# Transformer block: attention, convolution and recurrent mixers, then gated feed-forward

A Trainium2 kernel in Tile, and a series of changes to it. Each change is traced through the code, then its result is given.

The kernel takes 256 tokens of width 2048 through normalised mixer projections, stick-breaking attention, a gated convolution, a linear recurrence, an output projection, and a gated feed-forward with residuals. Each operand of the streamed weight matmuls is split into a rounded part `hi` and a remainder `lo`, and `product` sums three TensorE matmuls for each 128-row half of a weight piece and token tile; weights stream in through `load`, `prep`, `take` and `release`. `block` runs the matmuls into an `acc` pair (four PSUM slots, so two pairs) and calls `side.slot()` once per weight piece. `Side` is host code: it steps generator jobs by rank against a VectorE and ScalarE budget of 1.6 per slot, capped at 2.9, so their instructions are emitted between the matmuls. PE, Activation and DVE keep the emitted order, `Shelf` lends 12 SBUF places and four PSUM banks, and Tile adds the waits between engines.

## The inputs

The reference program's inputs, by name, type and shape:

~~~text
x: float32 [1, 256, 2048]
w_in: float32 [1, 2048, 5120]
w_out: float32 [1, 2048, 2048]
g_pre_mix: float32 [1, 2048]
g_post_mix: float32 [1, 2048]
g_pre_ffn: float32 [1, 2048]
g_post_ffn: float32 [1, 2048]
g_attn_grp: float32 [1, 1024]
g_conv_grp: float32 [1, 512]
g_lru_grp: float32 [1, 512]
dw_conv_w: float32 [1, 31, 512]
dw_conv_b: float32 [1, 512]
conv_ln_g: float32 [1, 512]
conv_ln_b: float32 [1, 512]
lru_conv_w: float32 [1, 4, 512]
lru_conv_b: float32 [1, 512]
lru_w_a: float32 [1, 4, 128, 128]
lru_b_a: float32 [1, 512]
lru_w_i: float32 [1, 4, 128, 128]
lru_b_i: float32 [1, 512]
lru_lambda: float32 [1, 512]
w_gate: float32 [1, 2048, 5632]
w_up: float32 [1, 2048, 5632]
w_down: float32 [1, 5632, 2048]
~~~

## The kernel

This version passes the check below.

~~~python
from contextlib import ExitStack
import numpy as np
import concourse.bass as bass
import concourse.tile as tile
from concourse import mybir
from concourse._compat import with_exitstack
from concourse.masks import make_identity
F32 = mybir.dt.float32
F32R = mybir.dt.float32r
AF = mybir.ActivationFunctionType
ALU = mybir.AluOpType
ENG = mybir.EngineType
P = 128
D = 2048
S = 256
NT = S // P
KD = D // P
CB = 512
NH = 8
DH = 128
FF = 5632
NFB = FF // CB
NFK = FF // P
EPS = 1e-6
DW = 31
LW = 4
PAD = DW - 1
NZ = 3 * P
NEG = -1.0e30
NRAW = 4
NPARTS = 5
NEARLY = 4
NBUSY = 6
NSHELF = 12
PLACE = 4 * (LW - 1 + S)
PARAMS = (
    ("g_pre_mix", 16), ("g_pre_ffn", 16), ("g_attn_grp", 8), ("g_conv_grp", 4), ("g_lru_grp", 4), ("dw_conv_b", 4),
    ("conv_ln_g", 4), ("conv_ln_b", 4), ("lru_conv_b", 4), ("lru_b_a", 4), ("lru_b_i", 4),
    ("lru_lambda", 4), ("lru_conv_w", LW * 4), ("dw_conv_w", DW * 4),
)
POFF = {}
_o = 0
for _n, _w in PARAMS:
    POFF[_n] = _o
    _o += _w
NPAR = _o
QB, KB, VB, CVB, CGB, RXB, RYB = 0, 2, 4, 6, 7, 8, 9
WAIT = (0.0, 0.0, 0)
ONPE = (0.0, 0.0, 3)
SOON = (0.0, 0.0, 2)
class Side:
    RATE = (1.6, 1.6)
    MOST = 2.9
    def __init__(self):
        self.left = [0.0, 0.0]
        self.jobs = []
        self.n = 0
    def add(self, rank, gen):
        job = [rank, gen, next(gen), self.n]
        self.jobs.append(job)
        self.jobs.sort(key=lambda j: j[0])
        return job
    def slot(self):
        self.n += 1
        self.left = [min(left + rate, self.MOST) for left, rate in zip(self.left, self.RATE)]
        for job in list(self.jobs):
            while True:
                cost, apart = job[2][:2], job[2][2]
                if self.n < job[3] + apart or any(c and left <= 0 for c, left in zip(cost, self.left)):
                    break
                self.left = [left - c for left, c in zip(self.left, cost)]
                waits = job[2] is WAIT
                if not waits:
                    job[3] = self.n
                try:
                    job[2] = next(job[1])
                except StopIteration:
                    self.jobs.remove(job)
                    break
                if waits and job[2] is WAIT:
                    break
    def need(self, *jobs):
        n = self.n
        while any(j in self.jobs for j in jobs):
            self.slot()
            assert self.n < n + 500, [(j[1].__name__, j[2], j[1].gi_frame.f_lineno) for j in self.jobs]
class Shelf:
    def __init__(self, places):
        self.free = list(places)
        self.lent = []
    def lend(self, *args):
        place = self.free.pop(0)
        tile = place(*args)
        self.lent.append((tile, place))
        return tile
    def back(self, *tiles):
        for tile in tiles:
            n = next(n for n, (t, _) in enumerate(self.lent) if t is tile)
            self.free.append(self.lent.pop(n)[1])
@with_exitstack
def block_kernel(ctx, tc, xT, x_tok, params, w_in, w_out, w_gate, w_up, w_down, lru_w, g_post, g_post2, out):
    nc = tc.nc
    V, A, T, G = nc.vector, nc.scalar, nc.tensor, nc.gpsimd
    ctx.enter_context(tc.manual_schedule(engines={ENG.PE, ENG.Activation, ENG.DVE}))
    const = ctx.enter_context(tc.tile_pool(name="const", bufs=1))
    small = ctx.enter_context(tc.tile_pool(name="small", bufs=2))
    res = ctx.enter_context(tc.tile_pool(name="res", bufs=1))
    wp = ctx.enter_context(tc.tile_pool(name="wp", bufs=1))
    ps = ctx.enter_context(tc.tile_pool(name="ps", bufs=1, space=bass.MemoryType.PSUM))
    side = Side()
    banks = Shelf([lambda i=i: ps.tile([P, CB], F32, tag=f"bank{i}", name="bank") for i in range(4)])
    def acc_pair():
        return [ps.tile([P, CB], F32, tag="acc", name="acc", bufs=4) for _ in range(NT)]
    mixers = [RXB, CVB, CGB, RYB, QB, KB, QB + 1, KB + 1, VB, VB + 1]
    stream = [w_in[b, c] for b in mixers for c in range(8)]
    for cs in ((6, 7), (0, 1, 2, 3), (4, 5)):
        stream += [w_out[b, c] for b in range(4) for c in cs]
    for i in range(NFB):
        stream += [w_gate[i, c] for c in range(8)] + [w_up[i, c] for c in range(8)]
    stream += [w_down[b, c] for b in range(4) for c in range(NFK // 2)]
    gate0 = (len(mixers) + 4) * 8
    down0 = gate0 + NFB * 16
    early = range(gate0 + 1, gate0 + 1 + NEARLY)
    raws, parts = {}, {}
    at = {"load": 0, "prep": 0, "use": 0, "done": 0}
    def load(i, raw=None):
        raws[i] = wp.tile([P, 2, CB], F32, tag="raw", name="raw", bufs=NRAW) if raw is None else raw
        nc.sync.dma_start(out=raws[i], in_=stream[i])
    def prep(i, tiles=None):
        raw = raws.pop(i)
        hi, lo = tiles or (wp.tile([P, 2, CB], F32R, tag=n, name=n, bufs=NPARTS) for n in ("hi", "lo"))
        if gate0 <= i < down0:
            for kk in range(2):
                g = pv("g_pre_ffn", (i - gate0) % 8 * 2 + kk)
                A.activation(hi[:, kk, :], raw[:, kk, :], AF.Copy, scale=g)
                V.scalar_tensor_tensor(out=lo[:, kk, :], in0=raw[:, kk, :], scalar=g, in1=hi[:, kk, :].bitcast(F32),
                                       op0=ALU.mult, op1=ALU.subtract)
        else:
            A.copy(out=hi, in_=raw)
            V.tensor_tensor(out=lo, in0=raw, in1=hi.bitcast(F32), op=ALU.subtract)
        parts[i] = (hi, lo)
    def load_next():
        while at["load"] in early:
            at["load"] += 1
        if at["load"] < min(len(stream), at["prep"] + NRAW):
            load(at["load"])
            at["load"] += 1
    def top_up_one():
        i = at["prep"]
        if i == len(stream):
            return False
        if i not in early:
            if i - at["done"] - sum(at["done"] <= e < i for e in early) >= NPARTS:
                return False
            if at["load"] <= i:
                load_next()
            prep(i)
        at["prep"] += 1
        load_next()
        return True
    def top_up():
        while top_up_one():
            pass
    def take():
        i = at["use"]
        at["use"] = i + 1
        return parts.pop(i)
    def release():
        at["done"] += 1
        top_up()
    def product(acc, x, k, t, w, kk, first, last):
        ts = slice(t * P, (t + 1) * P)
        (xh, xl), (hi, lo) = x, w
        T.matmul(acc, xh(k)[:, ts], hi[:, kk, :], start=first, stop=False)
        T.matmul(acc, xh(k)[:, ts], lo[:, kk, :], start=False, stop=False)
        T.matmul(acc, xl(k)[:, ts], hi[:, kk, :], start=False, stop=last)
    def block(acc, x, ks, first=True, last=True):
        for n in range(0, len(ks), 2):
            w = take()
            for t in range(NT):
                for kk in range(2):
                    k = n + kk
                    product(acc[t], x, ks[k], t, w, kk, first and k == 0, last and k == len(ks) - 1)
            side.slot()
            release()
    def rows(ks, ws):
        return [(k, ws[n // 2], n % 2) for n, k in enumerate(ks)]
    def half(acc, x, t, part, first=False, last=False):
        for n, (k, w, kk) in enumerate(part):
            product(acc, x, k, t, w, kk, first and n == 0, last and n == len(part) - 1)
    par = const.tile([P, NPAR], F32, name="par")
    ident = const.tile([P, P], F32, name="ident")
    make_identity(nc, ident)
    ones = const.tile([P, P], F32, name="ones")
    G.memset(ones, 1.0)
    later = const.tile([P, P], F32, name="later")
    G.affine_select(out=later, in_=ones, pattern=[[-1, P]], compare_op=ALU.is_ge, fill=0.0, base=0, channel_multiplier=1)
    warm = const.tile([P, 1], F32, name="warm")
    tiny = const.tile([P, 1], F32, name="tiny")
    G.memset(tiny, 1e-30)
    rpre = const.tile([P, NT], F32, name="rpre")
    rlru = const.tile([P, NT], F32, name="rlru")
    rconv = const.tile([P, NT], F32, name="rconv")
    rattn = const.tile([P, NT], F32, name="rattn")
    rpost = const.tile([P, NT], F32, name="rpost")
    rffn = const.tile([P, NT], F32, name="rffn")
    rout = const.tile([P, NT], F32, name="rout")
    def pv(name, i):
        return par[:, POFF[name] + i:POFF[name] + i + 1]
    xt = res.tile([P, NT, D], F32, name="xt")
    def place(pool, tag, size=4 * S):
        def make(a=4, b=S, dtype=F32):
            t = pool.tile([P, size], dtype, tag=tag, name="w")
            return t[:, :a * b].rearrange("p (a b) -> p a b", a=a)
        return make
    mixa = tc.tile_pool(name="mixa", bufs=1)
    mixb = tc.tile_pool(name="mixb", bufs=1, side="right")
    workp = tc.tile_pool(name="workp", bufs=1)
    convp = tc.tile_pool(name="convp", bufs=1, side="right")
    mh, ml = [None] * 4, [None] * 4
    def mix_parts(pool, *groups):
        for i in groups:
            mh[i] = pool.tile([P, 4, S], F32R, name=f"mh{i}")
            ml[i] = pool.tile([P, 4, S], F32R, name=f"ml{i}")
    mix_parts(mixa.__enter__(), 2)
    work = workp.__enter__()
    shelf = Shelf([place(work, f"w{i}", PLACE) for i in range(NSHELF)])
    xs = ctx.enter_context(tc.tile_pool(name="xs", bufs=1, side="right"))
    xh, xl = ([place(xs, f"x{n}{i}")(4, S, F32R) for i in range(4)] for n in range(2))
    mix_parts(mixb.__enter__(), 0, 1, 3)
    conv = convp.__enter__()
    u = conv.tile([P, 4, PAD + S], F32, name="u")
    G.memset(u[:, :, :PAD], 0.0)
    def of(hi, lo):
        return tuple(lambda k, tiles=tiles: tiles[k // 4][:, k % 4, :] for tiles in (hi, lo))
    def toks(tile):
        return tile.rearrange("p a b -> p (a b)").rearrange("p (t c) -> p t c", t=NT)
    def rsqrt_steps(dst, ss, scale, shape):
        v, y, e = (small.tile(shape, F32, tag=f"rs{n}{shape[1]}", name="rs") for n in range(3))
        def before():
            V.tensor_scalar(out=v, in0=ss, scalar1=scale, scalar2=EPS, op0=ALU.mult, op1=ALU.add)
        def root():
            A.activation(y, v, AF.Sqrt)
        def after():
            V.reciprocal(y, y)
            V.tensor_tensor(out=e, in0=y, in1=y, op=ALU.mult)
            V.tensor_tensor(out=e, in0=e, in1=v, op=ALU.mult)
            V.tensor_scalar(out=e, in0=e, scalar1=-0.5, scalar2=1.5, op0=ALU.mult, op1=ALU.add)
            V.tensor_tensor(out=dst, in0=y, in1=e, op=ALU.mult)
        return before, root, after
    def rsqrt_now(dst, ss, scale, shape):
        for f in rsqrt_steps(dst, ss, scale, shape):
            f()
    def rsqrt_job(dst, ss, scale, shape, done=None):
        before, root, after = rsqrt_steps(dst, ss, scale, shape)
        yield 0.1, 0.3, 1
        before()
        if done is not None:
            done()
        root()
        yield 0.5, 0, 1
        after()
    def squares(dst, src):
        for j in range(4):
            junk = small.tile([P, CB], F32, tag="junk", name="junk", bufs=1)
            A.activation(junk, src[:, j * CB:(j + 1) * CB], AF.Square, accum_out=dst[:, j:j + 1])
    def load_x(raw, k, n):
        nc.sync.dma_start(out=raw[:, k % 4:k % 4 + n, :], in_=xT[:, k:k + n, :])
    def split_x(raw, ks):
        for k in ks:
            i, j, g = k // 4, k % 4, pv("g_pre_mix", k)
            if k == 0:
                V.tensor_scalar(out=xh[i][:, j, :], in0=raw[:, j, :], scalar1=g, scalar2=None, op0=ALU.mult)
            else:
                A.activation(xh[i][:, j, :], raw[:, j, :], AF.Copy, scale=g)
            V.scalar_tensor_tensor(out=xl[i][:, j, :], in0=raw[:, j, :], scalar=g, in1=xh[i][:, j, :].bitcast(F32),
                                   op0=ALU.mult, op1=ALU.subtract)
    def scaled(dst, acc, func=AF.Copy):
        for t in range(NT):
            A.activation(dst[:, t, :], acc[t], func, scale=rpre[:, t:t + 1])
    def transposes(src, t):
        b = banks.lend()
        for c in range(4):
            T.transpose(out=b[:, c * P:(c + 1) * P], in_=src[:, t, c * P:(c + 1) * P], identity=ident)
        return b
    def channels_job(src, dst, pad=0):
        tps = []
        yield ONPE
        while len(banks.free) < NT:
            yield WAIT
        for t in range(NT):
            tps.append(transposes(toks(src), t))
        shelf.back(src)
        yield 0, 0.96, 1
        for t in range(NT):
            A.copy(out=dst[:, :, pad + t * P:pad + (t + 1) * P], in_=tps[t].rearrange("p (c t) -> p c t", c=4))
        banks.back(*tps)
    def lend_job(n=1):
        while len(shelf.free) < n:
            yield WAIT
    st = {}
    def to_channels_job(name, acc, pad=0):
        yield from lend_job(2)
        tok, dst = shelf.lend(), shelf.lend(4, pad + S)
        if pad:
            G.memset(dst[:, :, :pad], 0.0)
        yield 0, 1.14, 1
        scaled(toks(tok), acc)
        yield from channels_job(tok, dst, pad)
        st[name] = dst
    def to_tokens_job(name, acc):
        yield from lend_job()
        v = shelf.lend()
        yield 0, 1.14, 1
        scaled(toks(v), acc)
        st[name] = v
    def gate_job(name, acc):
        yield from lend_job()
        sg = shelf.lend()
        yield 0, 1.14, 1
        scaled(toks(sg), acc, AF.Sigmoid)
        cv = st.pop("cv")
        yield 1.13, 0, 1
        V.tensor_tensor(out=sg, in0=sg, in1=cv, op=ALU.mult)
        shelf.back(cv)
        yield from channels_job(sg, u, PAD)
        st[name] = u
    def gelu_job(name, acc):
        yield from lend_job(2)
        y, g = shelf.lend(), shelf.lend()
        yield 0, 1.14, 1
        scaled(toks(y), acc)
        yield 0, 1.14, 0
        scaled(toks(g), acc, AF.Square)
        c = float(np.sqrt(2.0 / np.pi))
        yield 1.8, 0, 1
        V.tensor_scalar(out=g, in0=g, scalar1=c * 0.044715, scalar2=c, op0=ALU.mult, op1=ALU.add)
        V.tensor_tensor(out=g, in0=g, in1=y, op=ALU.mult)
        yield 0, 0.95, 1
        A.activation(g, g, AF.Tanh)
        yield 1.2, 0, 1
        V.scalar_tensor_tensor(out=g, in0=g, scalar=1.0, in1=y, op0=ALU.add, op1=ALU.mult)
        yield from channels_job(g, y)
        st[name] = y
    def fold(src):
        V.tensor_tensor(out=src[:, 0:2, :], in0=src[:, 0:2, :], in1=src[:, 2:4, :], op=ALU.add)
        V.tensor_tensor(out=src[:, 0, :], in0=src[:, 0, :], in1=src[:, 1, :], op=ALU.add)
    def token_sums(src):
        b = banks.lend()
        for t in range(NT):
            T.matmul(b[:, t:t + 1], src[:, t * P:(t + 1) * P], ones[:, 0:1], start=True, stop=True)
        return b
    def group_job(y, gname, slot, r):
        yield from lend_job()
        sq = shelf.lend()
        yield 0, 1.45, 1
        for n in range(4):
            A.activation(mh[slot][:, n, :], y[:, n, :], AF.Copy, scale=pv(gname, n))
        yield 1.6, 0, 1
        for n in range(4):
            V.scalar_tensor_tensor(out=ml[slot][:, n, :], in0=y[:, n, :], scalar=pv(gname, n),
                                   in1=mh[slot][:, n, :].bitcast(F32), op0=ALU.mult, op1=ALU.subtract)
        st[f"mixed{slot}"] = True
        yield 0, 0.95, 0
        A.activation(sq, y, AF.Square)
        shelf.back(y)
        yield 0.93, 0, 1
        fold(sq)
        yield ONPE
        while not banks.free:
            yield WAIT
        b = token_sums(sq[:, 0, :])
        shelf.back(sq)
        yield from rsqrt_job(r, b[:, :NT], 1.0 / 512, [P, NT], lambda: banks.back(b))
        st["rlru" if slot == 3 else "rconv"] = True
    sp = {n: const.tile([P, 4], F32, name=f"sp{n}") for n in (4, 8)}
    def lru_consts():
        lam = par[:, POFF["lru_lambda"]:POFF["lru_lambda"] + 4]
        na, e, m, q, s, s2, w = (const.tile([P, 4], F32, name=f"lc{i}") for i in range(7))
        yield 0, 0.2, 1
        A.activation(na, lam, AF.Abs)
        yield 0, 1.5, 1
        A.activation(e, na, AF.Exp, scale=-1.0)
        yield 0, 1.5, 1
        A.activation(q, e, AF.Ln)
        yield 1.4, 0, 1
        V.tensor_tensor(out=q, in0=q, in1=na, op=ALU.add)
        V.tensor_scalar(out=q, in0=q, scalar1=-1.0, scalar2=1.0, op0=ALU.mult, op1=ALU.add)
        V.tensor_tensor(out=e, in0=e, in1=q, op=ALU.mult)
        V.tensor_scalar(out=s, in0=e, scalar1=2.0, scalar2=None, op0=ALU.add)
        V.reciprocal(s, s)
        V.tensor_tensor(out=s, in0=s, in1=e, op=ALU.mult)
        V.tensor_tensor(out=s2, in0=s, in1=s, op=ALU.mult)
        V.memset(w, 1.0 / 17)
        yield 1.4, 0, 0
        for n in (15, 13, 11, 9, 7, 5, 3, 1):
            V.tensor_tensor(out=w, in0=w, in1=s2, op=ALU.mult)
            V.tensor_scalar(out=w, in0=w, scalar1=1.0 / n, scalar2=None, op0=ALU.add)
        V.tensor_tensor(out=w, in0=w, in1=s, op=ALU.mult)
        V.tensor_scalar(out=m, in0=lam, scalar1=-1.0, scalar2=0.0, op0=ALU.mult, op1=ALU.max)
        V.scalar_tensor_tensor(out=w, in0=w, scalar=2.0, in1=m, op0=ALU.mult, op1=ALU.add)
        for n, f in ((4, 4.0), (8, -8.0)):
            V.tensor_scalar(out=sp[n], in0=w, scalar1=f, scalar2=None, op0=ALU.mult)
    def lru_job():
        while "rx" not in st:
            yield WAIT
        yield from lend_job(5)
        xr, r, i, z = (shelf.lend() for _ in range(4))
        lw = shelf.lend(8, P)
        nc.sync.dma_start(out=lw, in_=lru_w)
        rx = st.pop("rx")
        yield 0, 1.45, 1
        for n in range(4):
            A.activation(xr[:, n, :], rx[:, n, 0:S], AF.Identity, scale=pv("lru_conv_w", n), bias=pv("lru_conv_b", n))
        for j in range(1, LW):
            yield 1.6, 0, int(j == 1)
            for n in range(4):
                V.scalar_tensor_tensor(out=xr[:, n, :], in0=rx[:, n, j:j + S], scalar=pv("lru_conv_w", j * 4 + n),
                                       in1=xr[:, n, :], op0=ALU.mult, op1=ALU.add)
        for h in range(2):
            yield ONPE
            while len(banks.free) < 2:
                yield WAIT
            gs = []
            for n in (2 * h, 2 * h + 1):
                g = banks.lend()
                T.matmul(g[:, :S], lw[:, n, :], xr[:, n, :], start=True, stop=True)
                T.matmul(g[:, S:], lw[:, 4 + n, :], xr[:, n, :], start=True, stop=True)
                gs.append((n, g))
            yield 0, 1.45, 1
            for n, g in gs:
                A.activation(r[:, n, :], g[:, :S], AF.Sigmoid, bias=pv("lru_b_a", n))
                A.activation(i[:, n, :], g[:, S:], AF.Sigmoid, bias=pv("lru_b_i", n))
                banks.back(g)
        shelf.back(rx, lw)
        yield 1.13, 2.7, 1
        V.tensor_tensor(out=i, in0=i, in1=xr, op=ALU.mult)
        for n in range(4):
            A.activation(z[:, n, :], r[:, n, :], AF.Exp, scale=sp[8][:, n:n + 1])
        yield 0, 1.45, 0
        for n in range(4):
            A.activation(r[:, n, :], r[:, n, :], AF.Tanh, scale=sp[4][:, n:n + 1])
        yield 0, 0.95, 0
        A.activation(z, z, AF.Copy, bias=1.0)
        d = xr
        yield 0.6, 0, 1
        V.tensor_scalar(out=d, in0=r, scalar1=1.0, scalar2=None, op0=ALU.add)
        yield 1.2, 0, 0
        V.tensor_tensor(out=d, in0=d, in1=z, op=ALU.mult)
        yield 1.2, 0, 0
        V.scalar_tensor_tensor(out=d, in0=d, scalar=-4.0, in1=z, op0=ALU.add, op1=ALU.mult)
        yield 1.13, 0, 0
        V.tensor_tensor(out=i, in0=i, in1=d, op=ALU.mult)
        yield 0, 2.2, 1
        A.activation(z, r, AF.Ln, bias=tiny)
        yield from lend_job()
        y = shelf.lend()
        yield 0, 2.2, 0
        A.activation(z, z, AF.Exp, scale=-0.5)
        yield 0, 2.2, 0
        A.activation(y, r, AF.Sqrt)
        yield from lend_job()
        y2 = shelf.lend()
        yield 0, 0.95, 0
        A.activation(y2, y, AF.Square)
        yield 0, 0.95, 0
        A.activation(d, d, AF.Copy, scale=-0.5, bias=-1.0)
        yield 1.13, 0, 1
        V.tensor_tensor(out=r, in0=r, in1=y2, op=ALU.subtract)
        shelf.back(y2)
        yield 1.13, 0, 0
        V.tensor_tensor(out=r, in0=r, in1=z, op=ALU.mult)
        shelf.back(z)
        yield 1.2, 0, 0
        V.scalar_tensor_tensor(out=r, in0=r, scalar=0.5, in1=y, op0=ALU.mult, op1=ALU.add)
        shelf.back(y)
        yield 1.13, 0, 0
        V.tensor_tensor(out=i, in0=i, in1=r, op=ALU.mult)
        yield 1.4, 0, 1
        for n in range(4):
            V.tensor_tensor_scan(out=r[:, n, :], data0=d[:, n, :], data1=i[:, n, :], initial=0.0, op0=ALU.mult, op1=ALU.add)
        shelf.back(d, i)
        while "gy" not in st:
            yield WAIT
        gy = st.pop("gy")
        yield 1.2, 0, 0
        V.scalar_tensor_tensor(out=r, in0=gy, scalar=-0.25, in1=r, op0=ALU.mult, op1=ALU.mult)
        shelf.back(gy)
        yield from group_job(r, "g_lru_grp", 3, rlru)
    def conv_job():
        while "u" not in st:
            yield WAIT
        yield from lend_job()
        cy = shelf.lend()
        yield 0, 1.45, 1
        for n in range(4):
            A.activation(cy[:, n, :], u[:, n, 0:S], AF.Identity, scale=pv("dw_conv_w", n), bias=pv("dw_conv_b", n))
        for j in range(1, DW):
            for n in range(4):
                yield 0.4, 0, int(n == 0 and j == 1)
                V.scalar_tensor_tensor(out=cy[:, n, :], in0=u[:, n, j:j + S], scalar=pv("dw_conv_w", j * 4 + n),
                                       in1=cy[:, n, :], op0=ALU.mult, op1=ALU.add)
        yield from lend_job()
        s = shelf.lend()
        yield 0.93, 0, 0
        V.tensor_tensor(out=s[:, 0:2, :], in0=cy[:, 0:2, :], in1=cy[:, 2:4, :], op=ALU.add)
        V.tensor_tensor(out=s[:, 0, :], in0=s[:, 0, :], in1=s[:, 1, :], op=ALU.add)
        yield ONPE
        while not banks.free:
            yield WAIT
        b = banks.lend()
        T.matmul(b[:, :S], ones, s[:, 0, :], start=True, stop=True)
        yield 1.2, 0, 1
        V.scalar_tensor_tensor(out=cy, in0=b[:, :S].rearrange("p (a t) -> p a t", a=1).broadcast_to([P, 4, S]),
                               scalar=-1.0 / 512, in1=cy, op0=ALU.mult, op1=ALU.add)
        yield 0, 0.95, 1
        A.activation(s, cy, AF.Square)
        banks.back(b)
        yield 0.93, 0, 1
        fold(s)
        yield ONPE
        while not banks.free:
            yield WAIT
        b = token_sums(s[:, 0, :])
        shelf.back(s)
        r = small.tile([P, NT], F32, tag="lnr", name="lnr")
        yield from rsqrt_job(r, b[:, :NT], 1.0 / 512, [P, NT])
        yield from lend_job(2)
        diag, sg = shelf.lend(), shelf.lend()
        yield 0, 0.5, 1
        for t in range(NT):
            A.activation(diag[:, t, :P], ident, AF.Copy, scale=r[:, t:t + 1])
        yield ONPE
        for t in range(NT):
            T.matmul(b[:, t * P:(t + 1) * P], ones, diag[:, t, :P], start=True, stop=True)
        shelf.back(diag)
        yield 1.2, 0, 1
        V.tensor_tensor(out=cy, in0=b[:, :S].rearrange("p (a t) -> p a t", a=1).broadcast_to([P, 4, S]), in1=cy, op=ALU.mult)
        banks.back(b)
        yield 0, 2.8, 1
        for n in range(4):
            A.activation(sg[:, n, :], cy[:, n, :], AF.Sigmoid, bias=pv("conv_ln_b", n), scale=pv("conv_ln_g", n))
        yield 0, 1.45, 0
        for n in range(4):
            A.activation(cy[:, n, :], cy[:, n, :], AF.Identity, bias=pv("conv_ln_b", n), scale=pv("conv_ln_g", n))
        yield 1.13, 0, 1
        V.tensor_tensor(out=cy, in0=cy, in1=sg, op=ALU.mult)
        shelf.back(sg)
        yield from group_job(cy, "g_conv_grp", 2, rconv)
    def attn_job(grp, p):
        while f"q{grp}" not in st or f"k{grp}" not in st:
            yield WAIT
        while p and f"z{grp}" not in st:
            yield WAIT
        yield from lend_job(4)
        z, e, eh, el = (shelf.lend(2, NZ, dt) for dt in (F32, F32, F32R, F32R))
        first, third = (slice(None), slice(None), slice(0, S)), (slice(None), slice(None), slice(S, NZ))
        yield SOON
        while len(banks.free) < 2:
            yield WAIT
        q, k = st[f"q{grp}"], st[f"k{grp}"]
        bs = []
        for a in range(2):
            j = 2 * p + a
            b = banks.lend()
            bs.append(b)
            T.matmul(b[:, :S], k[:, j, :P], q[:, j, :], start=True, stop=True)
            T.matmul(b[:, S:NZ], k[:, j, P:], q[:, j, P:], start=True, stop=True)
        st[f"z{grp}"] = True
        if p:
            shelf.back(q, k)
        yield 0, 0.9, 1
        for a in range(2):
            A.activation(z[:, a, :], bs[a][:, :NZ], AF.Copy, scale=float(DH) ** -0.5)
        banks.back(*bs)
        for c in (0, S):
            G.affine_select(out=z[:, :, c:c + P], in_=z[:, :, c:c + P], pattern=[[0, 2], [1, P]], compare_op=ALU.is_gt,
                            fill=NEG, base=0, channel_multiplier=-1)
        yield 0, 1.5, 1
        A.activation(e, z, AF.Abs)
        A.activation(e, e, AF.Exp, scale=-1.0)
        yield 0, 1.5, 0
        A.activation(e, e, AF.Ln, bias=1.0)
        yield 0.87, 0, 1
        V.scalar_tensor_tensor(out=e, in0=z, scalar=0.0, in1=e, op0=ALU.max, op1=ALU.add)
        yield 0, 0.73, 1
        A.copy(out=eh, in_=e)
        yield 0.87, 0, 1
        V.tensor_tensor(out=el, in0=e, in1=eh.bitcast(F32), op=ALU.subtract)
        yield SOON
        while len(banks.free) < 2:
            yield WAIT
        b, c = banks.lend(), banks.lend()
        bv = b.rearrange("p (a t) -> p a t", a=2)
        cv = c.rearrange("p (a t) -> p a t", a=2)[:, :, :P]
        T.matmul(bv, later_r, eh[first], start=True, stop=False)
        T.matmul(bv, later_r, el[first], start=False, stop=False)
        T.matmul(bv[:, :, P:], ones_r, eh[third], start=False, stop=False)
        T.matmul(bv[:, :, P:], ones_r, el[third], start=False, stop=True)
        T.matmul(cv, later_r, eh[third], start=True, stop=False)
        T.matmul(cv, later_r, el[third], start=False, stop=True)
        yield 0.94, 0, 1
        V.tensor_tensor(out=z[first], in0=z[first], in1=bv, op=ALU.subtract)
        V.tensor_tensor(out=z[third], in0=z[third], in1=cv, op=ALU.subtract)
        banks.back(b, c)
        shelf.back(e, eh, el)
        yield 0, 1.5, 1
        A.activation(z, z, AF.Exp)
        yield SOON
        while f"v{grp}" not in st or len(banks.free) < 2:
            yield WAIT
        v = st[f"v{grp}"]
        ys = []
        for a in range(2):
            js = slice((2 * p + a) * DH, (2 * p + a + 1) * DH)
            y = banks.lend()
            ys.append(y)
            T.matmul(y[:, :S], toks(v)[:, 0, js], z[:, a, :S], start=True, stop=False)
            T.matmul(y[:, P:S], toks(v)[:, 1, js], z[:, a, S:], start=False, stop=True)
        if p:
            shelf.back(v)
        yield from lend_job()
        e = shelf.lend(2, NZ)
        yield 0, 1.25, 1
        for a in range(2):
            j = 2 * p + a
            A.activation(mh[grp][:, j, :], ys[a][:, :S], AF.Copy, scale=pv("g_attn_grp", grp * 4 + j))
            A.activation(e[:, a, :S], ys[a][:, :S], AF.Square)
        yield 0.8, 0, 1
        for a in range(2):
            j = 2 * p + a
            V.scalar_tensor_tensor(out=ml[grp][:, j, :], in0=ys[a][:, :S], scalar=pv("g_attn_grp", grp * 4 + j),
                                   in1=mh[grp][:, j, :].bitcast(F32), op0=ALU.mult, op1=ALU.subtract)
        banks.back(*ys)
        shelf.back(z)
        yield 0.66, 0, 0
        if "ssa" in st:
            V.tensor_tensor(out=ssa, in0=ssa, in1=e[:, 0, :S], op=ALU.add)
            V.tensor_tensor(out=ssa, in0=ssa, in1=e[:, 1, :S], op=ALU.add)
        else:
            V.tensor_tensor(out=ssa, in0=e[:, 0, :S], in1=e[:, 1, :S], op=ALU.add)
        st["ssa"] = st.get("ssa", 0) + 1
        shelf.back(e)
        if st["ssa"] < 4:
            return
        st["mixed1"] = True
        yield SOON
        while not banks.free:
            yield WAIT
        b = token_sums(ssa)
        yield from rsqrt_job(rattn, b[:, :NT], 1.0 / 1024, [P, NT], lambda: banks.back(b))
        st["rattn"] = True
    ssa = const.tile([P, S], F32, name="ssa")
    later_r = const.tile([P, P], F32R, name="later_r")
    ones_r = const.tile([P, P], F32R, name="ones_r")
    A.copy(out=warm, in_=ones[:, 0:1])
    busy = banks.lend()
    for _ in range(NBUSY):
        T.matmul(busy[:, :P], ones, ones, start=True, stop=True)
    banks.back(busy)
    nc.sync.dma_start(out=par, in_=params)
    x0, x1 = shelf.lend(), shelf.lend()
    for i in range(2):
        raws[i] = wp.tile([P, 2, CB], F32, tag="raw", name="raw", bufs=NRAW)
        parts[i] = tuple(wp.tile([P, 2, CB], F32R, tag=n, name=n, bufs=NPARTS) for n in ("hi", "lo"))
    def load_half(i, kk):
        nc.sync.dma_start(out=raws[i][:, kk, :], in_=stream[i][:, kk, :])
    def prep_half(i, kk):
        raw, (hi, lo) = raws[i][:, kk, :], parts[i]
        A.copy(out=hi[:, kk, :], in_=raw)
        V.tensor_tensor(out=lo[:, kk, :], in0=raw, in1=hi[:, kk, :].bitcast(F32), op=ALU.subtract)
    load_half(0, 0)
    load_x(x0, 0, 1)
    load_half(0, 1)
    load_x(x0, 1, 1)
    load_half(1, 0)
    load_x(x0, 2, 2)
    load_half(1, 1)
    at["load"] = 2
    split_x(x0, (0,))
    prep_half(0, 0)
    split_x(x0, (1,))
    prep_half(0, 1)
    split_x(x0, (2,))
    prep_half(1, 0)
    split_x(x0, (3,))
    prep_half(1, 1)
    shelf.back(x0)
    raws.clear()
    load_x(x1, 4, 2)
    load_next()
    load_x(x1, 6, 2)
    at["prep"] = 2
    load_next()
    split_x(x1, (4, 5))
    top_up_one()
    split_x(x1, (6, 7))
    shelf.back(x1)
    A.copy(out=later_r, in_=later)
    A.copy(out=ones_r, in_=ones)
    def start_job():
        for i in (2, 3):
            yield from lend_job()
            raw = shelf.lend()
            load_x(raw, 4 * i, 4)
            yield 0, 0, 1
            split_x(raw, range(4 * i, 4 * i + 4))
            shelf.back(raw)
        for t in range(NT):
            yield 0, 0, 2
            nc.sync.dma_start(out=xt[:, t, :], in_=x_tok[t * P:(t + 1) * P, :])
        sst = small.tile([P, 4 * NT], F32, tag="sst", name="sst", bufs=1)
        s2 = small.tile([P, NT], F32, tag="s2", name="s2", bufs=1)
        for t in range(NT):
            yield 0, 2.5, 2
            squares(sst[:, t * 4:(t + 1) * 4], xt[:, t, :])
        yield 0.2, 0, 1
        V.tensor_reduce(out=s2, in_=sst.rearrange("p (t j) -> p t j", j=4), op=ALU.add, axis=mybir.AxisListType.X)
        yield from rsqrt_job(rpre, s2, 1.0 / D, [P, NT])
        st["rpre"] = True
        yield from lru_consts()
    jobs = {}
    side.add(0, start_job())
    top_up()
    makers = {
        CVB: lambda acc: to_tokens_job("cv", acc), CGB: lambda acc: gate_job("u", acc),
        RXB: lambda acc: to_channels_job("rx", acc, LW - 1), RYB: lambda acc: gelu_job("gy", acc),
        QB: lambda acc: to_channels_job("q0", acc), KB: lambda acc: to_channels_job("k0", acc),
        VB: lambda acc: to_tokens_job("v0", acc), QB + 1: lambda acc: to_channels_job("q1", acc),
        KB + 1: lambda acc: to_channels_job("k1", acc), VB + 1: lambda acc: to_tokens_job("v1", acc),
    }
    def evac_job(b, acc):
        while "rpre" not in st:
            yield WAIT
        yield from makers[b](acc)
    jobs["lru"] = side.add(2, lru_job())
    for grp in range(2):
        for p in range(2):
            jobs["attn", grp, p] = side.add(3 + 2 * grp + p, attn_job(grp, p))
    jobs["conv"] = side.add(7, conv_job())
    evacs = []
    for b in mixers:
        acc = acc_pair()
        block(acc, of(xh, xl), list(range(KD)))
        evacs.append(side.add(1, evac_job(b, acc)))
    both = [place(xs, f"x1{b}")(NT, CB) for b in range(4)]
    o = [[both[b][:, t, :] for b in range(4)] for t in range(NT)]
    mixed = of(mh, ml)
    def lru_out_job(b, acc):
        while "rlru" not in st:
            yield WAIT
        yield 0, 1.14, 1
        for t in range(NT):
            A.activation(o[t][b], acc[t], AF.Copy, scale=rlru[:, t:t + 1])
    def attn_out_job(b, acc):
        while "rattn" not in st:
            yield WAIT
        yield 1.33, 0, 1
        for t in range(NT):
            V.scalar_tensor_tensor(out=o[t][b], in0=acc[t], scalar=rattn[:, t:t + 1], in1=o[t][b], op0=ALU.mult, op1=ALU.add)
    while "mixed3" not in st:
        side.slot()
    for b in range(4):
        acc = acc_pair()
        block(acc, mixed, list(range(12, 16)))
        side.add(0, lru_out_job(b, acc))
    gpost = []
    def early_job():
        for b in range(0, 4, 2):
            yield from lend_job()
            g = toks(shelf.lend())
            nc.sync.dma_start(out=g.rearrange("p t c -> p (t c)"), in_=g_post[:, b * CB:(b + 2) * CB].broadcast_to([P, 2 * CB]))
            gpost.extend(g[:, t, :] for t in range(NT))
        for i in early:
            yield from lend_job(3)
            raw = shelf.lend(2, CB)
            load(i, raw)
            tiles = [shelf.lend(2, CB, F32R) for _ in range(2)]
            yield 1.4, 1.2, 2
            prep(i, tiles)
            shelf.back(raw)
    for b in range(4):
        acc = acc_pair()
        block(acc, mixed, list(range(4)), last=False)
        while "mixed1" not in st:
            side.slot()
        block(acc, mixed, list(range(4, 8)), first=False)
        ob = side.add(0, attn_out_job(b, acc))
        if b == 1:
            ej = side.add(8, early_job())
    while "mixed2" not in st:
        side.slot()
    kc = list(range(8, 12))
    sso = const.tile([P, NT, 4], F32, name="sso")
    spre = const.tile([P, NT], F32, name="spre")
    def cols(b):
        return slice(b * CB, (b + 1) * CB)
    def partial(ss, t):
        V.tensor_reduce(out=spre[:, t:t + 1], in_=ss[:, t, 0:3], op=ALU.add, axis=mybir.AxisListType.X)
        V.tensor_scalar(out=spre[:, t:t + 1], in0=spre[:, t:t + 1], scalar1=1.0 / D, scalar2=EPS, op0=ALU.mult, op1=ALU.add)
    def close_rms(dst, ss, t):
        v, y, e = (small.tile([P, 1], F32, tag=f"cr{n}", name="cr") for n in range(3))
        V.tensor_scalar(out=v, in0=ss[:, t, 3:4], scalar1=1.0 / D, scalar2=spre[:, t:t + 1], op0=ALU.mult, op1=ALU.add)
        A.activation(y, v, AF.Sqrt)
        V.reciprocal(y, y)
        V.scalar_tensor_tensor(out=e, in0=y, scalar=y, in1=v, op0=ALU.mult, op1=ALU.mult)
        V.tensor_scalar(out=e, in0=e, scalar1=-0.5, scalar2=1.5, op0=ALU.mult, op1=ALU.add)
        V.tensor_tensor(out=dst[:, t:t + 1], in0=y, in1=e, op=ALU.mult)
    def warm_root():
        z = small.tile([P, 1], F32, tag="wr", name="wr")
        A.activation(z, ones[:, 0:1], AF.Sqrt)
    def conv_out(t, b, acc):
        V.scalar_tensor_tensor(out=o[t][b], in0=acc, scalar=rconv[:, t:t + 1], in1=o[t][b], op0=ALU.mult, op1=ALU.add)
    def square_o(t, b):
        junk = small.tile([P, CB], F32, tag="junk", name="junk", bufs=1)
        A.activation(junk, o[t][b], AF.Square, accum_out=sso[:, t, b:b + 1])
    def gain_o(t, b):
        V.tensor_tensor(out=o[t][b], in0=o[t][b], in1=gpost[b], op=ALU.mult)
    def conv_out_job(b, acc):
        while "rconv" not in st:
            yield WAIT
        yield 1.33, 0, 0
        for t in range(NT):
            conv_out(t, b, acc[t])
        yield 0, 1.2, 1
        for t in range(NT):
            square_o(t, b)
        if b == 0:
            yield 1.2, 0, 1
            for t in range(NT):
                gain_o(t, b)
    side.need(*jobs.values())
    convp.__exit__(None, None, None)
    mixb.__exit__(None, None, None)
    hlp = ctx.enter_context(tc.tile_pool(name="hlp", bufs=1, side="right"))
    hl = [place(hlp, f"hl{i}")(4, S, F32R) for i in range(4)]
    accs = [acc_pair(), acc_pair()]
    block(accs[0], mixed, kc)
    cj = [side.add(0, conv_out_job(0, accs[0]))]
    block(accs[1], mixed, kc)
    cj.append(side.add(0, conv_out_job(1, accs[1])))
    side.need(ob, ej, *cj)
    def h_part(t, b):
        V.scalar_tensor_tensor(out=xt[:, t, cols(b)], in0=o[t][b], scalar=rpost[:, t:t + 1], in1=xt[:, t, cols(b)],
                               op0=ALU.mult, op1=ALU.add)
    def h_turn(t, b):
        bank = turned[t, b] = banks.lend()
        for c in range(4):
            T.transpose(out=bank[:, c * P:(c + 1) * P], in_=xt[:, t, b * CB + c * P:b * CB + (c + 1) * P], identity=ident)
    def h_hi(t, b):
        A.copy(out=hh[b][:, :, t * P:(t + 1) * P], in_=turned[t, b].rearrange("p (c t) -> p c t", c=4))
    def h_lo(t, b):
        ts, bank = slice(t * P, (t + 1) * P), turned.pop((t, b))
        V.tensor_tensor(out=hl[b][:, :, ts], in0=bank.rearrange("p (c t) -> p c t", c=4),
                        in1=hh[b][:, :, ts].bitcast(F32), op=ALU.subtract)
        banks.back(bank)
    turned = {}
    warm_root()
    hh = [place(xs, f"x0{i}")(4, S, F32R) for i in range(4)]
    hidden = of(hh, hl)
    kh = list(range(KD))
    acc2, acc3 = acc_pair(), acc_pair()
    ws = [take() for _ in range(4)]
    r2, r3 = rows(kc, ws[:2]), rows(kc, ws[2:])
    half(acc2[0], mixed, 0, r2, True, True)
    half(acc3[0], mixed, 0, r3, True, True)
    half(acc2[1], mixed, 1, r2, True, True)
    half(acc3[1], mixed, 1, r3[:3], first=True)
    conv_out(0, 2, acc2[0])
    square_o(0, 2)
    gain_o(0, 1)
    partial(sso, 0)
    conv_out(0, 3, acc3[0])
    square_o(0, 3)
    gain_o(1, 1)
    close_rms(rpost, sso, 0)
    h_part(0, 0)
    h_part(0, 1)
    h_turn(0, 0)
    half(acc3[1], mixed, 1, r3[3:], last=True)
    h_turn(0, 1)
    h_hi(0, 0)
    conv_out(1, 2, acc2[1])
    h_lo(0, 0)
    square_o(1, 2)
    partial(sso, 1)
    conv_out(1, 3, acc3[1])
    h_hi(0, 1)
    square_o(1, 3)
    h_lo(0, 1)
    gain_o(0, 2)
    close_rms(rpost, sso, 1)
    acc = acc_pair()
    ws = [take() for _ in range(4)]
    r = rows(kh[:8], ws)
    half(acc[0], hidden, 0, r[:7], first=True)
    h_part(1, 0)
    h_part(1, 1)
    h_turn(1, 0)
    half(acc[0], hidden, 0, r[7:])
    h_turn(1, 1)
    h_hi(1, 0)
    h_lo(1, 0)
    h_part(0, 2)
    h_hi(1, 1)
    h_lo(1, 1)
    gain_o(1, 2)
    h_part(1, 2)
    gain_o(0, 3)
    gain_o(1, 3)
    half(acc[1], hidden, 1, r[:3], first=True)
    h_turn(0, 2)
    half(acc[1], hidden, 1, r[3:4])
    h_hi(0, 2)
    h_part(0, 3)
    h_lo(0, 2)
    h_part(1, 3)
    release()
    half(acc[1], hidden, 1, r[4:7])
    h_turn(1, 2)
    half(acc[1], hidden, 1, r[7:])
    h_hi(1, 2)
    h_lo(1, 2)
    release()
    release()
    release()
    r = rows(kh[8:10], [take()])
    for t in range(NT):
        half(acc[t], hidden, t, r)
    for t in range(NT):
        h_turn(t, 3)
        h_hi(t, 3)
        h_lo(t, 3)
    for _ in range(5):
        release()
    def h_job():
        ssh = const.tile([P, 4 * NT], F32, name="ssh")
        s2 = small.tile([P, NT], F32, tag="s2", name="s2", bufs=1)
        for t in range(NT):
            yield 0, 2.5, 1
            squares(ssh[:, t * 4:(t + 1) * 4], xt[:, t, :])
        yield 0.2, 0, 1
        V.tensor_reduce(out=s2, in_=ssh.rearrange("p (t j) -> p t j", j=4), op=ALU.add, axis=mybir.AxisListType.X)
        yield from rsqrt_job(rffn, s2, 1.0 / D, [P, NT])
    hj = side.add(0, h_job())
    block(acc, hidden, kh[10:], first=False)
    side.need(hj)
    workp.__exit__(None, None, None)
    mixa.__exit__(None, None, None)
    ffp = ctx.enter_context(tc.tile_pool(name="ffp", bufs=1))
    fh, fl = ([place(ffp, f"f{n}{i}")(4, S, F32R) for i in range(NFB - 2)] +
              [place(xs, f"x1{2 * n + i}")(4, S, F32R) for i in range(2)] for n in range(2))
    ss = [ffp.tile([P, CB], F32, name=f"s{t}") for t in range(NT)]
    def silu_job(acc):
        yield 0, 1.14, 1
        for t in range(NT):
            A.activation(ss[t], acc[t], AF.Sigmoid, scale=rffn[:, t:t + 1])
        yield 1.33, 0, 1
        for t in range(NT):
            V.scalar_tensor_tensor(out=ss[t], in0=acc[t], scalar=rffn[:, t:t + 1], in1=ss[t], op0=ALU.mult, op1=ALU.mult)
    def up_job(i, acc):
        yield 1.33, 0, 1
        for t in range(NT):
            V.scalar_tensor_tensor(out=ss[t], in0=acc[t], scalar=rffn[:, t:t + 1], in1=ss[t], op0=ALU.mult, op1=ALU.mult)
        yield ONPE
        tps = []
        for t in range(NT):
            b = banks.lend()
            for c in range(4):
                T.transpose(out=b[:, c * P:(c + 1) * P], in_=ss[t][:, c * P:(c + 1) * P], identity=ident)
            tps.append(b)
        yield 1.3, 0.96, 1
        for t in range(NT):
            ts = slice(t * P, (t + 1) * P)
            tp = tps[t].rearrange("p (c t) -> p c t", c=4)
            A.copy(out=fh[i][:, :, ts], in_=tp)
            V.tensor_tensor(out=fl[i][:, :, ts], in0=tp, in1=fh[i][:, :, ts].bitcast(F32), op=ALU.subtract)
        banks.back(*tps)
    for i in range(NFB):
        if i:
            acc = acc_pair()
            block(acc, hidden, kh)
        side.add(0, silu_job(acc))
        acc = acc_pair()
        block(acc, hidden, kh)
        last_up = side.add(0, up_job(i, acc))
    y2 = [[None] * 4 for _ in range(NT)]
    ss2 = const.tile([P, NT, 4], F32, name="ss2")
    gp2 = [None] * 4
    for b in range(4):
        gp2[b] = place(hlp, f"hl{b}")(1, CB)[:, 0, :]
        nc.sync.dma_start(out=gp2[b], in_=g_post2[:, cols(b)].broadcast_to([P, CB]))
        both = place(xs, f"x0{b}")(NT, CB)
        for t in range(NT):
            y2[t][b] = both[:, t, :]
    def square_y(t, b, acc):
        junk = small.tile([P, CB], F32, tag="junk", name="junk", bufs=1)
        A.activation(junk, acc, AF.Square, accum_out=ss2[:, t, b:b + 1])
    def gain_y(t, b, acc):
        V.tensor_tensor(out=y2[t][b], in0=acc, in1=gp2[b], op=ALU.mult)
    def y_job(b, acc):
        yield 1.2, 0.6, 1
        for t in range(NT):
            square_y(t, b, acc[t])
            gain_y(t, b, acc[t])
        if b == 2:
            yield 0.6, 0, 1
            for t in range(NT):
                partial(ss2, t)
    def final(t, b):
        V.scalar_tensor_tensor(out=xt[:, t, cols(b)], in0=y2[t][b], scalar=rout[:, t:t + 1], in1=xt[:, t, cols(b)],
                               op0=ALU.mult, op1=ALU.add)
        nc.sync.dma_start(out=out[t * P:(t + 1) * P, cols(b)], in_=xt[:, t, cols(b)])
    kf = list(range(NFK))
    ff = of(fh, fl)
    for b in range(3):
        acc = acc_pair()
        block(acc, ff, kf)
        yj = side.add(0, y_job(b, acc))
    acc = acc_pair()
    block(acc, ff, kf[:-8], last=False)
    side.need(yj)
    warm_root()
    r = rows(kf[-8:], [take() for _ in range(4)])
    for t in range(NT):
        half(acc[t], ff, t, r, last=True)
    for t in range(NT):
        square_y(t, 3, acc[t])
        close_rms(rout, ss2, t)
        for b in range(4):
            if b == 3:
                gain_y(t, 3, acc[t])
            final(t, b)
def _blocks(w):
    k, n = w.shape
    return np.ascontiguousarray(w.reshape(k // 256, 2, P, n // CB, CB).transpose(3, 0, 2, 1, 4))
def _columns(v):
    v = v.reshape(-1, v.shape[-1] // P, P)
    return v.reshape(-1, P).T
def kernel(**inputs):
    import concourse.bacc as bacc
    from concourse.bass_utils import run_bass_kernel_spmd
    a = {n: np.asarray(v) for n, v in inputs.items()}
    x = a["x"].reshape(S, D)
    arrays = {
        "xT": np.ascontiguousarray(x.T.reshape(KD, P, S).transpose(1, 0, 2)),
        "x_tok": np.ascontiguousarray(x),
        "params": np.ascontiguousarray(np.concatenate([_columns(a[n][0]) for n, _ in PARAMS], axis=1)),
        "w_in": _blocks(a["w_in"][0]),
        "w_out": _blocks(a["w_out"][0]),
        "w_gate": _blocks(a["w_gate"][0]),
        "w_up": _blocks(a["w_up"][0]),
        "w_down": _blocks(a["w_down"][0]),
        "lru_w": np.ascontiguousarray(np.concatenate([a["lru_w_a"][0], a["lru_w_i"][0]], axis=0).transpose(1, 0, 2)),
        "g_post": np.ascontiguousarray(a["g_post_mix"].reshape(1, D)),
        "g_post2": np.ascontiguousarray(a["g_post_ffn"].reshape(1, D)),
    }
    nc = bacc.Bacc("TRN2", target_bir_lowering=False, num_devices=1)
    args = [nc.dram_tensor(n, v.shape, mybir.dt.from_np(v.dtype), kind="ExternalInput").ap() for n, v in arrays.items()]
    args.append(nc.dram_tensor("out", (S, D), F32, kind="ExternalOutput").ap())
    with tile.TileContext(nc) as tc:
        block_kernel(tc, *args)
    r = run_bass_kernel_spmd(nc, [arrays], core_ids=[0])
    return r.results[0]["out"].reshape(1, S, D)
~~~

## The check

Each version is built for the chip and then run in the instruction-level simulator with its race detector on. The run must end, and the outputs must be finite and agree with the reference within bounds. A version can fail by a data race (a PSUM bank conflict among them), a semaphore race, a deadlock, NaN or inf, wrong values, a read of memory that it has not written, or a refusal by the build. The simulator fills memory that was never written with NaN and refuses most reads of bytes that still belong to an earlier tile. Tile gives a tile its slot at its first write; tiles of one tag take their slots in the order in which the code first writes them, while other ready work may be reordered; a deadlock over slots is found when the kernel is built.

## Change 1, to the kernel above

~~~diff
--- before.py
+++ after.py
@@ -80,10 +80,8 @@
                 if waits and job[2] is WAIT:
                     break
     def need(self, *jobs):
-        n = self.n
         while any(j in self.jobs for j in jobs):
             self.slot()
-            assert self.n < n + 500, [(j[1].__name__, j[2], j[1].gi_frame.f_lineno) for j in self.jobs]
 class Shelf:
     def __init__(self, places):
         self.free = list(places)
@@ -1007,10 +1005,11 @@
             yield 0.6, 0, 1
             for t in range(NT):
                 partial(ss2, t)
-    def final(t, b):
-        V.scalar_tensor_tensor(out=xt[:, t, cols(b)], in0=y2[t][b], scalar=rout[:, t:t + 1], in1=xt[:, t, cols(b)],
-                               op0=ALU.mult, op1=ALU.add)
-        nc.sync.dma_start(out=out[t * P:(t + 1) * P, cols(b)], in_=xt[:, t, cols(b)])
+    def final(t, c, n):
+        cs, b = slice(c, c + n), c // CB
+        V.scalar_tensor_tensor(out=xt[:, t, cs], in0=y2[t][b][:, c - b * CB:c - b * CB + n], scalar=rout[:, t:t + 1],
+                               in1=xt[:, t, cs], op0=ALU.mult, op1=ALU.add)
+        nc.sync.dma_start(out=out[t * P:(t + 1) * P, cs], in_=xt[:, t, cs])
     kf = list(range(NFK))
     ff = of(fh, fl)
     for b in range(3):
@@ -1026,11 +1025,10 @@
         half(acc[t], ff, t, r, last=True)
     for t in range(NT):
         square_y(t, 3, acc[t])
+        gain_y(t, 3, acc[t])
         close_rms(rout, ss2, t)
-        for b in range(4):
-            if b == 3:
-                gain_y(t, 3, acc[t])
-            final(t, b)
+        for c, n in ((0, CB // 2), (CB // 2, CB // 2), (CB, CB), (2 * CB, CB), (3 * CB, CB)):
+            final(t, c, n)
 def _blocks(w):
     k, n = w.shape
     return np.ascontiguousarray(w.reshape(k // 256, 2, P, n // CB, CB).transpose(3, 0, 2, 1, 4))
~~~

The change drops the 500-slot assert from `Side.need`, lets `final` take a column start and width so that the first block is stored in two halves, and moves `gain_y(t, 3, acc[t])` ahead of `close_rms`. Two things are to be checked: whether the five `(c, n)` ranges index `y2[t][b]` and `xt` over each column exactly once, and whether `y2[t][3]` is written before `final` reads it.

`final` now computes `cs, b = slice(c, c + n), c // CB` with `CB` 512. The five pairs start at 0, 256, 512, 1024 and 1536 with widths 256, 256, 512, 512, 512, so `b` is 0, 0, 1, 2, 3. The slices inside `y2[t][b]` are 0:256, 256:512, then 0:512 three times. Each range begins where the last ends and the widths sum to 2048, so every column of `xt` is updated once. Each store reads the `cs` its own VectorE instruction wrote, into disjoint parts of `out`.

`gain_y(t, 3, acc[t])` follows `half(acc[t], ff, t, r, last=True)`, so `acc[t]` is a finished sum. It writes all 512 columns of `y2[t][3]`; the only reader, `final` at `c` 1536, comes later, and Tile orders write before read. The Trainium skill's page "PSUM — Partial Sum Buffer" says two engines reading one bank and quadrant together collide; Tile serialises `square_y` and `gain_y` on that bank. `close_rms` reads `ss2` and `spre`, neither touched by `gain_y`, and writes column `t` of `rout` before any `final` of that `t`. The dropped assert emitted no instruction.

Verdict: it passes the check.

Result: the version passed the check.

## Change 2, to the kernel above

~~~diff
--- before.py
+++ after.py
@@ -111,7 +111,7 @@
     banks = Shelf([lambda i=i: ps.tile([P, CB], F32, tag=f"bank{i}", name="bank") for i in range(4)])
     def acc_pair():
         return [ps.tile([P, CB], F32, tag="acc", name="acc", bufs=4) for _ in range(NT)]
-    mixers = [RXB, CVB, CGB, RYB, QB, KB, QB + 1, KB + 1, VB, VB + 1]
+    mixers = [RXB, CVB, CGB, RYB, QB, KB, VB, QB + 1, KB + 1, VB + 1]
     stream = [w_in[b, c] for b in mixers for c in range(8)]
     for cs in ((6, 7), (0, 1, 2, 3), (4, 5)):
         stream += [w_out[b, c] for b in range(4) for c in cs]
@@ -125,7 +125,11 @@
     at = {"load": 0, "prep": 0, "use": 0, "done": 0}
     def load(i, raw=None):
         raws[i] = wp.tile([P, 2, CB], F32, tag="raw", name="raw", bufs=NRAW) if raw is None else raw
-        nc.sync.dma_start(out=raws[i], in_=stream[i])
+        if i < 2:
+            for kk in range(2):
+                nc.sync.dma_start(out=raws[i][:, kk, :], in_=stream[i][:, kk, :])
+        else:
+            nc.sync.dma_start(out=raws[i], in_=stream[i])
     def prep(i, tiles=None):
         raw = raws.pop(i)
         hi, lo = tiles or (wp.tile([P, 2, CB], F32R, tag=n, name=n, bufs=NPARTS) for n in ("hi", "lo"))
@@ -136,8 +140,9 @@
                 V.scalar_tensor_tensor(out=lo[:, kk, :], in0=raw[:, kk, :], scalar=g, in1=hi[:, kk, :].bitcast(F32),
                                        op0=ALU.mult, op1=ALU.subtract)
         else:
-            A.copy(out=hi, in_=raw)
-            V.tensor_tensor(out=lo, in0=raw, in1=hi.bitcast(F32), op=ALU.subtract)
+            for sl in ((slice(0, 1), slice(1, 2)) if i < 2 else (slice(0, 2),)):
+                A.copy(out=hi[:, sl, :], in_=raw[:, sl, :])
+                V.tensor_tensor(out=lo[:, sl, :], in0=raw[:, sl, :], in1=hi[:, sl, :].bitcast(F32), op=ALU.subtract)
         parts[i] = (hi, lo)
     def load_next():
         while at["load"] in early:
~~~

The change moves `VB` ahead of `QB + 1` and `KB + 1` in `mixers`, and gives `load` and `prep` a two-half path for `i < 2`. Two things are to be checked: whether every `evac_job` gets its `shelf` places and reads its `acc` pair before a later `block` needs those `acc` slots, and whether `prep` still fills all of `hi` and `lo` for every stream index.

Each mixer block takes eight slots, and its `evac_job` is added right after. `rpre` is set at slot 13, where the first evacuation finds 12 places. Stepping `Side.slot` onward, the next five find 11, 5, 6, 7 and 10 free and take at most 2. At slot 53 the two group-0 attention jobs borrow four places each, and the second returns `q` and `k`. After slot 56 `cy` and those eight are out, so `VB` finds 3 and takes 1. `QB + 1`, `KB + 1` and `VB + 1` find 7, 10 and 2 and take 2, 2 and 1.

None waits for a place, so `scaled` is emitted at slots 13, 17, 25, 33, 41, 49, 57, 65, 73 and 81. The pair of `VB` is next written by the ninth block, whose matmuls start after slot 64; the pair of `VB + 1` after slot 82. Later, `mixed1` is set at slot 93, and the first `attn_out_job` reads its pair at slot 98, before the matmuls after slot 99 that reuse it. `stream` and `makers[b]` both follow `mixers`.

`at["load"]` and `at["prep"]` are set to 2 after the `load_half` and `prep_half` calls, so both functions only see `i` of 2 or more. In the `else` branch of `prep`, `sl` is then `slice(0, 2)`, which covers both rows of `hi` and `lo`; the branch for gate and up pieces is unchanged.

Verdict: it passes the check.

Result: the version passed the check.

## Change 3, on top of change 1

~~~diff
--- before.py
+++ after.py
@@ -80,8 +80,10 @@
                 if waits and job[2] is WAIT:
                     break
     def need(self, *jobs):
+        n = self.n
         while any(j in self.jobs for j in jobs):
             self.slot()
+            assert self.n < n + 500, [(j[1].__name__, j[2], j[1].gi_frame.f_lineno) for j in self.jobs]
 class Shelf:
     def __init__(self, places):
         self.free = list(places)
@@ -109,7 +111,7 @@
     banks = Shelf([lambda i=i: ps.tile([P, CB], F32, tag=f"bank{i}", name="bank") for i in range(4)])
     def acc_pair():
         return [ps.tile([P, CB], F32, tag="acc", name="acc", bufs=4) for _ in range(NT)]
-    mixers = [RXB, CVB, CGB, RYB, QB, KB, QB + 1, KB + 1, VB, VB + 1]
+    mixers = [RXB, CVB, CGB, RYB, QB, KB, VB, QB + 1, KB + 1, VB + 1]
     stream = [w_in[b, c] for b in mixers for c in range(8)]
     for cs in ((6, 7), (0, 1, 2, 3), (4, 5)):
         stream += [w_out[b, c] for b in range(4) for c in cs]
@@ -123,7 +125,11 @@
     at = {"load": 0, "prep": 0, "use": 0, "done": 0}
     def load(i, raw=None):
         raws[i] = wp.tile([P, 2, CB], F32, tag="raw", name="raw", bufs=NRAW) if raw is None else raw
-        nc.sync.dma_start(out=raws[i], in_=stream[i])
+        if i < 2:
+            for kk in range(2):
+                nc.sync.dma_start(out=raws[i][:, kk, :], in_=stream[i][:, kk, :])
+        else:
+            nc.sync.dma_start(out=raws[i], in_=stream[i])
     def prep(i, tiles=None):
         raw = raws.pop(i)
         hi, lo = tiles or (wp.tile([P, 2, CB], F32R, tag=n, name=n, bufs=NPARTS) for n in ("hi", "lo"))
~~~

The change restores the 500-slot assert in `Side.need`, moves `VB` ahead of `QB + 1` and `KB + 1` in `mixers`, and splits the DMA in `load` for `i < 2`. Two things are to be checked: whether stream pieces 0 and 1 are each loaded whole before they are split, and whether each `evac_job` obtains `shelf` places before later blocks need its `acc` slots.

Pieces 0 and 1 are loaded by `load_half(0, 0)`, `load_half(0, 1)`, `load_half(1, 0)` and `load_half(1, 1)`, which fill both `kk` rows of `raws[0]` and `raws[1]`. The four `prep_half` calls stand below them, each reading the row its own DMA wrote, and Tile makes the copy wait for that DMA. `at["load"] = 2` follows the `load_half` calls, so `load` never receives `i` below 2; every call takes the `else` branch, one whole-piece DMA.

The first six `mixers` blocks keep their order and slots, and the seventh now belongs to `VB`. After its last slot, 56, `cy` and two attention jobs with four places each hold 9 of 12; `q0` and `k0` went back at slot 53. `VB` takes 1 of 3. After slots 64, 72 and 80 the holders number 5, 2 and 10, so `QB + 1`, `KB + 1` and `VB + 1` take 2 of 7, 2 of 10 and 1 of 2.

Each emits `scaled` one slot later: 57, 65, 73, 81. Their `acc` slots are rewritten by matmuls emitted after slots 64, 72, 80 and 82, so every read of a pair precedes its reuse. Later, `mixed1` is set at slot 93, and the first `attn_out_job` reads its pair at slot 98, before that pair is reused after slot 99.

Verdict: it passes the check.

Result: the version passed the check.

## Change 4, to the kernel above

~~~diff
--- before.py
+++ after.py
@@ -80,10 +80,8 @@
                 if waits and job[2] is WAIT:
                     break
     def need(self, *jobs):
-        n = self.n
         while any(j in self.jobs for j in jobs):
             self.slot()
-            assert self.n < n + 500, [(j[1].__name__, j[2], j[1].gi_frame.f_lineno) for j in self.jobs]
 class Shelf:
     def __init__(self, places):
         self.free = list(places)
@@ -922,6 +920,9 @@
     h_hi(1, 2)
     h_lo(1, 2)
     release()
+    for t in range(NT):
+        gain_o(t, 3)
+        h_part(t, 3)
     release()
     release()
     r = rows(kh[8:10], [take()])
@@ -1026,10 +1027,9 @@
         half(acc[t], ff, t, r, last=True)
     for t in range(NT):
         square_y(t, 3, acc[t])
+        gain_y(t, 3, acc[t])
         close_rms(rout, ss2, t)
         for b in range(4):
-            if b == 3:
-                gain_y(t, 3, acc[t])
             final(t, b)
 def _blocks(w):
     k, n = w.shape
~~~

The change drops the assert in `Side.need`, adds a loop calling `gain_o(t, 3)` and `h_part(t, 3)` after a `release()`, and moves `gain_y(t, 3, acc[t])` ahead of `close_rms`. Two things are to be checked: whether `y2[t][3]` is written from a finished `acc[t]` before `final` reads it, and whether `xt` receives block 3 of `o[t]`, scaled by `gpost[3]`, exactly once before `h_turn(t, 3)`.

`half(acc[t], ff, t, r, last=True)` closes both sums before the last loop. There `square_y` and `gain_y` read `acc[t]`, then `close_rms` works on `ss2`, `spre` and `rout`, and `final(t, 3)` reads `y2[t][3]` afterwards. `gain_y` writes that tile whole, so this place holds. The dropped assert emitted no instruction.

For block 3, columns 1536 to 2047, the code already has `gain_o(0, 3)`, `gain_o(1, 3)`, `h_part(0, 3)` and `h_part(1, 3)`. With o the value left by `conv_out(t, 3, ...)`, g being `gpost[3]` and r being `rpost`, these leave `o[t][3]` = o·g and `xt` = x + r·g·o. Both functions update in place. The added loop runs later: `gain_o(t, 3)` makes `o[t][3]` = o·g², and `h_part(t, 3)` makes `xt` = x + r·g·o + r·g²·o.

All these are VectorE instructions whose conflicting accesses Tile orders, so nothing races or hangs. The loop stands above `h_turn(t, 3)`, which therefore transposes the twice-updated block for `hh[3]` and `hl[3]`. `squares` in `h_job` sums it into `rffn`, and `final` adds to it as the residual. The stored output is finite and wrong.

Verdict: it gives wrong values.

Result: the version gave wrong values.

~~~text
output 0 (1, 256, 2048): relative error 9.268e-01 (under 2e-2 is asked for); farthest at (0, 245, 1747): 58.24403381347656 for -26.926401138305664
~~~
